# A change to a kernel

A Trainium2 kernel in raw Bass. Each change is traced through the code before it is run; then its result is given, and at the end why.

## The inputs

From the reference program:

~~~python
D_MODEL = 2048
BATCH = 1
SEQ = 256
DEPTH = 1
ROPE_THETA = 500000.0
NORM_EPS = 1e-6
BLOCK = 128
MAX_POS_OFFSET = 1024
MLA_HEADS = D_MODEL // 128
MLA_NOPE = 128
MLA_ROPE = 64
MLA_V = 128
MLA_QK = MLA_NOPE + MLA_ROPE
MLA_KV_RANK = D_MODEL // 4
MLA_WIDTH = MLA_HEADS * MLA_V
DIL_GROUPS = ((128, 1), (512, 4), (2048, 16))
DIL_N_GROUPS = 3
DIL_HEADS = D_MODEL // 256
DIL_HEAD_DIM = 128
DIL_ROT = DIL_HEAD_DIM // 4
DIL_WIDTH = DIL_HEADS * DIL_HEAD_DIM
DIL_QKV = 3 * DIL_N_GROUPS * DIL_WIDTH
IN_SIZES = (MLA_HEADS * MLA_QK, MLA_KV_RANK + MLA_ROPE, MLA_WIDTH, DIL_QKV, DIL_WIDTH, D_MODEL, D_MODEL)
IN_SPLITS = (3072, 3648, 5696, 14912, 15936, 17984)
IN_TOTAL = 20032
DEPTH_2 = 2
N_A_LAYERS = DEPTH_2 // 2
N_B_LAYERS = DEPTH_2 - N_A_LAYERS
HEAD_DIM = 128
N_HEADS = D_MODEL // HEAD_DIM
N_KV_A = 4
GROUP_A = N_HEADS // N_KV_A
IDX_HEADS = 16
IDX_DIM = 64
INDEX_TOPK = 256
PLE_DIM = 256
ROPE_THETA_2 = 10000.0
A_BLOCK = 64
B_BLOCK = 128
LN_EPS = 1e-5
def setup_inputs(seed=0):
    out = dict(first_inputs(seed))
    for name, value in second_inputs(seed + 1).items():
        if name != "x":
            out[name + "_2"] = value
    return out
def setup_inputs(seed=0):
    import zlib
    import numpy as np
    out = dict(_drawn_inputs(seed))
    spreads = {}
    factors = {'g_pre': 4.191, 'g_post': 5.315, 'g_kv': 8.0}
    for name, (base, spread) in spreads.items():
        noise = np.random.default_rng([zlib.crc32(name.encode()), seed]).standard_normal(out[name].shape)
        drawn = base * np.exp(spread * noise) if base else spread * noise
        out[name] = __import__('jax').numpy.asarray(drawn.astype(out[name].dtype))
    for name, factor in factors.items():
        out[name] = (out[name] * factor).astype(out[name].dtype)
    return out
~~~

## The kernel

This version passes the check below. Parts that the changes do not touch are left out, as marked.

~~~python
from contextlib import ExitStack
from collections import deque
import numpy as np
import concourse.bass as bass
from concourse import mybir
F32 = mybir.dt.float32
F32R = mybir.dt.float32r
I32 = mybir.dt.int32
ALU = mybir.AluOpType
ACT = mybir.ActivationFunctionType
AX = mybir.AxisListType.X
T = 256
# ... lines 13 to 53 left out
PARTIAL = (9, 2, 3, 4, 5, GATE0, 6, 7, 8)
# ... lines 55 to 146 left out
A0, A1, A2, A3 = 4, 5, 6, 7
# ... lines 148 to 211 left out
KIND = job_kinds()
# ... lines 213 to 271 left out
    runs, slots = {}, []
    def run(name, cols=512, operand="X", k0=0, k1=KT):
        runs[name] = (cols, operand, k0, k1)
# ... lines 275 to 351 left out
class Order:
    def __init__(self):
        self.plan = weight_plan()
        self.runs, self.slots = product_runs()
# ... lines 356 to 360 left out
        self.at = {x: s for s, x in enumerate(self.slots)}
# ... lines 362 to 374 left out
        self.home, self.before, self.nth = [], [], []
# ... lines 376 to 390 left out
        self.pair, turn, sums = {}, 0, 0
# ... lines 392 to 425 left out
    def counts(self):
        nth = {b: 1 for b in (3, A0, A1, A2, A3)}
        count = {"side": 4, "half": 0}
        self.fill, self.after, self.use, self.half = {}, {}, {}, {}
        self.nat, self.nat_before, self.seen_nat = {}, {}, []
        for kind, a, b in self.walk:
            if kind == "slot":
# ... lines 433 to 438 left out
                if self.slots[a][1] + 2 == self.runs[name][3]:
                    count["half"] += 1
                    self.half[name] = count["half"]
# ... lines 442 to 454 left out
def first_and_second_block(nc, i, out):
    o = Order()
    plan, slots, runs = o.plan, o.slots, o.runs
    fill, after, at, use = o.fill, o.after, o.at, o.use
    ctx = ExitStack()
    place = [0]
    for _, _, _, cols, _ in plan:
        place.append(place[-1] + 256 * cols)
    def sem(name):
        return ctx.enter_context(nc.semaphore(name))
    def sb(name, where, shape, dt=F32):
        return nc.alloc_sbuf_tensor_at(name, shape, dt, offset=where)
    P = [ctx.enter_context(nc.psum_tensor(f"G{n}", [128, 512], F32)) for n in range(4)]
    P += [ctx.enter_context(nc.psum_tensor(f"A{n}", [128, 512], F32)) for n in range(4)]
# ... lines 469 to 471 left out
    XH = sb("XH", 53376, [128, KT, T], F32R)
    XL = sb("XL", 69760, [128, KT, T], F32R)
    FT = sb("FT", 86144, [128, KT, T])
# ... lines 475 to 481 left out
    dil = sb("dil", 120448, [128, 9216])
# ... lines 483 to 488 left out
    sqx = dil[:, 0:4096].rearrange("p (k t) -> p k t", k=KT)
    spare = {n: dil[:, x:x + 1024].rearrange("p (h n) -> p h n", h=2) for n, x in zip(SPARED, (1024, 7744, 2048))}
    cs = dil[:, 4096:6144]
    rst = dil[:, 6656:6912]
    ang = dil[:, 6912:7200].rearrange("p (h f) -> p h f", h=2)
    turns = dil[:, 7200:7488].rearrange("p (h f) -> p h f", h=2)
    inv = dil[:, 7488:7632]
    cols_ = dil[:, 7632:7680]
    mods = dil[:, 7712:7744]
    crow = kept[0:1, 2:4].rearrange("p a h n -> p (a h n)")
    csil = small[:, 0:16]
    BH = sb("BH", 157312, [128, 8, T], F32R)
    BL = sb("BL", 165504, [128, 8, T], F32R)
    dqT = dil[:, 0:3072].rearrange("p (g h t) -> p g h t", g=3, h=4)
    dkT = dil[:, 3072:6144].rearrange("p (g h t) -> p g h t", g=3, h=4)
    dV = dil[:, 6144:9216].rearrange("p (g q n) -> p g q n", g=3, q=2)
    mqT = sb("mqT", 173696, [128, 6, T])
    mkT = sb("mkT", 179840, [128, 4, T])
# ... lines 507 to 510 left out
    rb = [sb(f"rb{n}", 197248 + 512 * n, [128, 128]) for n in range(2)]
    S1 = sb("S_", 198272, [128, 1536])
    PT1 = sb("PT_", 204416, [128, 1536])
    st1 = sb("st_", 210560, [128, 32])
# ... lines 515 to 520 stand in the diff
    Xn = sb("Xn", 173696, [128, 2, D])
    GG = sb("GG", 190080, [128, D])
    pT = sb("pT", 198272, [128, 4, T])
    accg = sb("accg", 202368, [128, D])
# ... lines 525 to 528 left out
    CP = sb("CP", 210560, [128, 3072])
    st2 = sb("st2", 222848, [128, 96])
    pen = sb("pen", 223232, [128, 384])
    kTa = dil[:, 0:1024].rearrange("p (h t) -> p h t", h=4)
    Va = dil[:, 1024:2048].rearrange("p (q n) -> p q n", q=2)
    qTa = dil[:, 2048:3072].rearrange("p (h t) -> p h t", h=4)
    Gd = [dil[:, 3072 + 1024 * n:4096 + 1024 * n].rearrange("p (q n) -> p q n", q=2) for n in range(2)]
    S2 = dil[:, 5120:6656]
    E2 = dil[:, 6656:8192]
    C2 = CP[:, 0:1536]
    PT2 = CP[:, 1536:3072]
    LB = CP[:, 0:D]
# ... lines 541 to 547 stand in the diff
    strict = masks[:, 1, :]
    ln_stats = small[:, 0:48].rearrange("p (h c s) -> p h c s", h=2, c=4)
    ln_mean = small[:, 48:52].rearrange("p (h s) -> p h s", h=2)
    raw_landed = [sem(f"raw_landed{n}") for n in range(NRAW + NADA + OPENING)]
    c_landed, cols_landed, inv_landed, pos_landed = sem("c_landed"), sem("cols_landed"), sem("inv_landed"), sem("pos_landed")
    x_landed = [sem(f"x_landed{n}") for n in range(4)]
    csil_landed, ident_landed, mask_landed = sem("csil_landed"), sem("ident_landed"), sem("mask_landed")
    gk_landed, gp_landed, gb_landed, x2_landed, pT_landed = (sem(f"{n}_landed") for n in ("gk", "gp", "gb", "x2", "pT"))
    strict_landed, lg_landed, lb_landed, pl_landed = (sem(f"{n}_landed") for n in ("strict", "lg", "lb", "pl"))
    spilled = {(layer, c): sem(f"spilled{layer}{c}") for layer in range(2) for c in range(4)}
    out_landed = [sem(f"out_landed{n}") for n in range(4)]
    slot_done, half_done, side_full, squares_summed = (sem(n) for n in ("slot_done", "half_done", "side_full", "squares_summed"))
    moved = [sem(f"moved_G{n}") for n in range(4)] + [sem(f"moved_A{n}") for n in range(4)]
    hi_done, lo_done, modulated, gated = (sem(n) for n in ("hi_done", "lo_done", "modulated", "gated"))
    x_hi, x_lo, side_hi, rows_made, rows_gp = (sem(n) for n in ("x_hi", "x_lo", "side_hi", "rows_made", "rows_gp"))
# ... lines 563 to 569 stand in the diff
    row_squared, rms_sum, rms_root, ln_var, ln_root, ln_ready, row_scaled, gained = (
        sem(n) for n in ("row_squared", "rms_sum", "rms_root", "ln_var", "ln_root", "ln_ready", "row_scaled", "gained"))
    log_made, decayed, ranked, penned = (sem(n) for n in ("log_made", "decayed", "ranked", "penned"))
    ple_added, vector_step, scalar_step = sem("ple_added"), sem("vector_step"), sem("scalar_step")
    def operand(name):
        return {"X": (XH, XL), "C": (CH, CL), "B": (BH, BL), "P": (None, None)}[runs[name][1]]
    def whole_operand(name):
# ... lines 577 to 589 stand in the diff
        if job[0] == "m":
            p = int(job[3])
            return (mqT[:, 3 * p:3 * p + 3, :] if job[2] == "q" else mkT[:, 2 * p:2 * p + 2, :]).rearrange("p h t -> p (h t)")
        if job[0:2] == "qi":
            c = int(job[2])
            return qiT[:, 3 * c:3 * c + (3, 3, 2)[c], :].rearrange("p h t -> p (h t)")
        return (qTa if job[1] == "q" else kTa)[:, :, :].rearrange("p h t -> p (h t)")
    def rope_parts(job):
        kind = KIND[job]
        if job == "kpe":
            return [(kpe[:, hf, 0:64].rearrange("p (h d) -> p h d", h=1), 0,
                     kpe[:, hf, 128:192].rearrange("p (h d) -> p h d", h=1), 1, R_MLA) for hf in range(2)]
# ... lines 602 to 614 left out
    def rope_views(job, hf):
        src, off, dst, heads, (f0, r) = rope_parts(job)[hf]
        late = KIND[job] == "qi" or job == "key" or job[0] in "ka"
        late = late and job != "kpe"
        width = 2 * r * heads
        x = src[:, :, off:off + 2 * r].rearrange("p h (s r) -> p h s r", s=2)
        ta = (rc if late else ra)[hf][:, 0:width].rearrange("p (h s r) -> p h s r", h=heads, s=2)
        tb = (rd if late else rb)[hf][:, 0:width].rearrange("p (h s r) -> p h s r", h=heads, s=2)
        c = cosT[:, hf, f0:f0 + r][:, None, None, :].to_broadcast([128, heads, 2, r])
        s = sinT[:, hf, f0:f0 + r][:, None, :].to_broadcast([128, heads, r])
        return x, ta, tb, c, s, dst.rearrange("p h (s r) -> p h s r", s=2)
    def shift_no(k):
        return next(o.ordinal[n] for n in range(len(plan)) if plan[n][0] == "ada"
# ... lines 628 to 633 stand in the diff
        return at[({"r1": "gd3", "r2": "aq3", "r3": "pg03", "r4": "bv3"}[job], 2 * j)]
    def last_slot(name):
        return at[(name, runs[name][3] - 2)]
    def ple_rows(job):
        return last_slot({"mx": "om3", "nx0": "oo3", "nx1": "oa3", "nx2": "ob3"}["mx" if job[:2] == "mx" else job])
    def mask_of(kind, qb, nk):
        return masks[:, kind, 128 * qb:128 * qb + nk]
# ... lines 641 to 647 left out
    def tensor_program():
        pe = nc.tensor
        def first_rows():
            pe.wait_ge(c_landed, 16)
            pe.wait_ge(ones_set, 1)
            for n in range(4):
                pe.matmul(P[A0 + n][:, :], ones[0:1, :], crow[:, 512 * n:512 * n + 512],
                          start=True, stop=True).then_inc(side_full, 1)
        def open_products():
            for kk in range(2):
                pe.wait_ge(h_ready, kk + 1)
                for x, n in enumerate(STARTED[:OPENING]):
# ... lines 660 to 673 left out
        def operand_ready(name, k):
# ... lines 675 to 680 left out
            elif name == "od0":
                for h in (k, k + 1):
                    bank, nth, _ = fill[(f"dil{h // 4}", 6 * (h % 4) + 5)][0]
# ... lines 684 to 699 left out
        def slot(s):
# ... lines 701 to 717 left out
            for kk, hf in ((0, 0), (1, 0), (0, 1), (1, 1)) if ends else ((0, 0), (0, 1), (1, 0), (1, 1)):
                k = k0 + kk
                acc = P[use[name][hf][0]][:, 0:cols]
                half = slice(hf * 128, (hf + 1) * 128)
                w = slice(kk * cols, (kk + 1) * cols)
                if s in o.whole:
                    ins = pe.matmul(acc, whole_operand(name)[:, k, half], raw[o.home[n]][:, w],
                                    start=(k == start), stop=(k == end - 1))
                else:
                    wh, wl = whi[o.rank[s] % NSPL][:, w], wlo[o.rank[s] % NSPL][:, w]
                    pe.matmul(acc, xh[:, k, half], wh, start=(k == start), stop=False)
                    pe.matmul(acc, xh[:, k, half], wl, start=False, stop=False)
                    ins = pe.matmul(acc, xl[:, k, half], wh, start=False, stop=(k == end - 1))
# ... lines 731 to 733 left out
        def transposes(f, srcs):
            bank, nth, _ = f
            pe.wait_ge(moved[bank], nth - 1)
            for n, a in enumerate(srcs):
                ins = pe.transpose(P[bank][0:a.shape[1], 128 * n:128 * n + 128], a, ident[:, :])
            ins.then_inc(side_full, 1)
        def rows_to_heads(job, step):
            kind, b = KIND[job], nat[o.nat[job]]
# ... lines 742 to 754 left out
            for n, f in enumerate(fill[(job, step)]):
                transposes(f, srcs[4 * n:4 * n + 4])
        def scores_wait(job):
            kind = KIND[job]
            if kind == "dil":
                jobs = [f"d{job[3]}{x}{g}" for g in range(3) for x in "qk"]
            elif job[0] == "m":
                jobs = [f"m{job[3]}{x}{p}" for x in "qk" for p in range(2)]
            elif kind == "att":
                jobs = ["ka", f"aq{job[3]}"] if job == "att0" else [f"aq{job[3]}"]
            else:
                jobs = [f"bq{job[2]}", f"bk{job[2]}"]
            for x in jobs:
                for bank, nth, _ in fill[(x, 0 if KIND[x] in ("copy", "mk") else 1)]:
                    pe.wait_ge(moved[bank], nth)
            if job == "mla0":
                bank, nth, _ = fill[("kpe", 2)][0]
                pe.wait_ge(moved[bank], nth)
        def scores(job, pairs):
            scores_wait(job)
            for bank, nth, _ in fill[(job, 0)]:
# ... lines 776 to 791 stand in the diff
            for bank, nth, _ in fill[(job, step - 1)]:
                pe.wait_ge(moved[bank], nth)
            for bank, nth, _ in fill[(job, step)]:
                pe.wait_ge(moved[bank], nth - 1)
            n = 0
            for qb in range(2):
                for h in range(4):
                    for kb in range(qb + 1):
                        ins = pe.matmul(P[A0 + qb][:, h * 128:(h + 1) * 128], PT[:, n * 128:(n + 1) * 128], v(h, kb),
                                        start=(kb == 0), stop=(kb == qb))
                        n += 1
                ins.then_inc(side_full, 1)
        def heads_turned(job, step, S, pv):
            rows = S[:, 0:1024].rearrange("p (q n) -> p q n", q=2)
            for bank, nth, _ in fill[(job, pv)]:
                pe.wait_ge(moved[bank], nth)
            for p, f in enumerate(fill[(job, step)]):
                transposes(f, [rows[:, qb, h * 128:(h + 1) * 128] for h in (2 * p, 2 * p + 1) for qb in range(2)])
# ... lines 810 to 817 stand in the diff
                weights_turned(job, step, S, 3)
            elif step == 5 and job[0] == "m":
                pe.wait_ge(mv_copied, after[(f"m{n}k1", 0, "mv_copied")])
                weighted_values(job, step, PT, lambda h, kb: mV[:, kb, h * 128:(h + 1) * 128])
            elif step == 5:
# ... lines 823 to 825 left out
                weighted_values(job, step, PT, lambda h, kb: Va[:, kb, n * 128:(n + 1) * 128])
            elif step == 7:
                heads_turned(job, step, S, 5)
        def stick(job, step):
            if step == 0:
                scores(job, lambda h, q, nk: [(qTa[:, h, q], kTa[:, h, 0:nk])])
            elif step == 8:
                weights_turned(job, step, S2, 7)
            elif step == 9:
                for bank, nth in use[f"bv{job[2]}"]:
                    pe.wait_ge(moved[bank], nth)
                weighted_values(job, step, PT2, lambda h, kb: Va[:, kb, h * 128:(h + 1) * 128])
            elif step == 11:
                heads_turned(job, step, S2, 9)
        def dilated(job, step):
            h, x = step // 6, step % 6
            f = fill[(job, step)]
            if x == 0:
                if h == 0:
                    scores_wait(job)
                for bank, nth, _ in f:
                    pe.wait_ge(moved[bank], nth - 1)
                for qb, g in [(a, b) for a in range(2) for b in range(3)]:
                    nk = 128 * (qb + 1)
                    bank, c = (A0, g * 128) if qb == 0 else ((A1, g * 256) if g < 2 else (A3, 0))
                    ins = pe.matmul(P[bank][:, c:c + nk], dqT[:, g, h, qb * 128:(qb + 1) * 128],
                                    dkT[:, g, h, 0:nk], start=True, stop=True)
                    if (qb, g) in ((0, 2), (1, 1), (1, 2)):
                        ins.then_inc(side_full, 1)
            elif x == 3:
                weights_turned(job, step, S1, step - 1)
            elif x == 4:
# ... lines 858 to 865 left out
                for n in range(9):
                    qb, g, kb = (0, n, 0) if n < 3 else (1, (n - 3) // 2, (n - 3) % 2)
                    ins = pe.matmul(P[A0][:, qb * 128:qb * 128 + 128], PT1[:, n * 128:(n + 1) * 128],
                                    dV[:, g, kb, h * 128:(h + 1) * 128], start=(n in (0, 3)), stop=(n in (2, 8)))
                ins.then_inc(side_full, 1)
# ... lines 871 to 874 left out
        def new_rows(job, step):
# ... lines 876 to 878 left out
            else:
                src, k = Xn, 2 * step
                part_job, c = f"np{job[2]}", step // 2
                pe.wait_ge(rows_made, after[(part_job, c, "rows_made")] + 4)
                if c and part_job != "np0":
# ... lines 884 to 902 stand in the diff
                if step == 1:
                    rows_to_heads(job, step)
            elif kind in ("copy", "mk"):
# ... lines 906 to 910 left out
            elif kind == "dil":
# ... lines 912 to 914 left out
            elif kind == "lat" and step == 2:
                b = nat[o.nat["kv0"]]
                pe.wait_ge(lat_normed, 1)
                for n, f in enumerate(fill[(job, step)]):
                    transposes(f, [b[:, hf, (2 * n + j) * 128:(2 * n + j + 1) * 128] for j in range(2) for hf in range(2)])
            elif kind == "kpe" and step == 2:
                pe.wait_ge(doubled, 1)
                transposes(fill[(job, step)][0], [kpe[:, hf, 128:256] for hf in range(2)])
# ... lines 923 to 925 left out
            elif kind == "topk" and fill[(job, step)]:
                index_scores(step)
            elif kind == "gg":
# ... lines 929 to 932 left out
                pe.matmul(P[bank][:, :], ones[:, :], accg[:, 512 * step:512 * step + 512],
                          start=True, stop=True).then_inc(side_full, 1)
            elif kind == "xr":
# ... lines 936 to 938 left out
                for n, f in enumerate(fill[(job, step)]):
# ... lines 940 to 943 left out
        for n in range(2):
            pe.wait_ge(sq_added, n + 1)
            for k in range(4):
                ins = pe.matmul(P[3][:, 0:T], ones[:, :], sqx[:, 8 * n + k, :], start=(n + k == 0), stop=(n + k == 4))
        ins.then_inc(squares_summed, 1)
        for _ in range(12):
            pe.matmul(P[2][:, 0:T], ones[:, :], sqx[:, 0, :], start=True, stop=True)
# ... lines 951 to 956 left out
    def scalar_program():
# ... lines 958 to 963 left out
        def squares(n):
            ac.wait_ge(x_landed[n], 16)
            s4 = slice(4 * n, 4 * n + 4)
            ac.activation(sqx[:, s4, :], FT[:, s4, :], ACT.Square).then_inc(squared, 1)
        def silu_of_c(n):
            ac.wait_ge(side_full, n + 1)
            ac.activation(cs[:, 512 * n:512 * n + 512], P[A0 + n][:, :], ACT.Silu).then_inc(moved[A0 + n], 1)
# ... lines 971 to 986 left out
        def product_done(name, hf):
            if hf == 0:
                ac.wait_ge(half_done, o.half[name])
            else:
                ac.wait_ge(slot_done, last_slot(name) + 1)
        def nat_room(name):
# ... lines 993 to 998 left out
            elif prev == "kv0":
                ac.wait_ge(side_full, fill[("lat", 2)][1][2])
            elif prev == "qi2":
                ac.wait_ge(side_full, fill[("key", 2)][0][2])
            elif kind == "mk":
                ac.wait_ge(side_full, fill[(prev, 0)][0][2])
                ac.wait_ge(mv_copied, after[(prev, 0, "mv_copied")])
            else:
                ac.wait_ge(side_full, fill[(prev, 0 if kind == "copy" else 1)][1][2])
# ... lines 1008 to 1031 left out
        def move_rows(name, dst, func=ACT.Copy):
            cols = runs[name][0]
            for hf in range(2):
                product_done(name, hf)
                bank = use[name][hf][0]
                ac.activation(dst[:, hf, 0:cols], P[bank][:, 0:cols], func).then_inc(moved[bank], 1)
        def move(name):
# ... lines 1039 to 1045 left out
            elif name == "kv1":
                b = nat[o.nat["kv0"]]
                for hf in range(2):
# ... lines 1049 to 1051 left out
                    ac.activation(kpe[:, hf, 0:64], P[bank][:, 224:288], ACT.Copy).then_inc(moved[bank], 1)
# ... lines 1053 to 1083 left out
        def move_part(name):
# ... lines 1085 to 1087 left out
            for hf in range(2):
                product_done(name, hf)
                bank = use[name][hf][0]
                dst = part[PARTIAL.index(n)][:, hf, :] if g == 0 else spare[n][:, hf, :]
                if g == 0 and hf == 0 and n in STARTED[-OPENING:]:
                    ac.wait_ge(slot_done, OPENING)
                ac.activation(dst, P[bank][:, :], ACT.Copy).then_inc(moved[bank], 1)
        def turned_rows(job, step, dst):
            bank, nth, no = fill[(job, step)][0]
            n = min(512, dst.shape[1])
            ac.wait_ge(side_full, no)
            ac.activation(dst[:, 0:n], P[bank][:, 0:n], ACT.Copy).then_inc(moved[bank], 1)
        def weights_moved(job, step, PT):
            for n in (0, 2):
                bank, nth, no = fill[(job, step)][n]
                w = min(512, PT.shape[1] - 512 * n) if KIND[job] != "dil" or n == 0 else 128
                ac.wait_ge(side_full, no)
                ac.activation(PT[:, 512 * n:512 * n + w], P[bank][:, 0:w], ACT.Copy).then_inc(moved[bank], 1)
        def heads_moved(job, step, tile0):
            bank, nth, no = fill[(job, step)][0]
            ac.wait_ge(side_full, no)
            ac.activation(FT[:, tile0:tile0 + 2, :], P[bank][:, :].rearrange("p (h n) -> p h n", h=2),
                          ACT.Copy).then_inc(moved[bank], 1)
        def exponentials(job, step):
            n, S, PT, st, scale = att_kind(job)
            qb = step - 2
# ... lines 1114 to 1120 stand in the diff
            ins.then_inc(exped, 1)
        def dilated(job, step):
            h, x = step // 6, step % 6
# ... lines 1124 to 1131 left out
            elif x == 5:
                bank, nth, no = fill[(job, step)][0]
                k = 4 * int(job[3]) + h
                ac.wait_ge(side_full, no)
                ac.activation(BH[:, k, :], P[bank][:, 0:256], ACT.Copy).then_inc(side_hi, 1)
        def stick(job, step):
            blocks = [slice(512 * m, 512 * m + 512) for m in range(3)]
            if step == 1:
                for m, sl in enumerate(blocks):
                    ac.wait_ge(moved[fill[(job, 0)][m][0]], fill[(job, 0)][m][1])
                    stick_step[m] = own(ac.activation(E2[:, sl], S2[:, sl], ACT.Abs))
            elif step == 2:
                for m, sl in enumerate(blocks):
                    ac.wait_ge(scalar_step, stick_step[m])
                    stick_step[m] = own(ac.activation(E2[:, sl], E2[:, sl], ACT.Exp, scale=-1.0))
            elif step == 3:
                for m, sl in enumerate(blocks):
# ... lines 1149 to 1157 left out
        def new_tiles(job, step):
            k = 4 * int(job[2]) + 2 * step if job[:2] == "mx" else 2 * step
            bank, nth, no = fill[(job, step)][0]
            ac.wait_ge(side_full, no)
# ... lines 1162 to 1173 left out
        def latent(step):
# ... lines 1175 to 1182 left out
            elif step == 2:
                for n, (bank, nth, no) in enumerate(fill[("lat", 2)]):
                    ac.wait_ge(side_full, no)
# ... lines 1186 to 1202 left out
        def piece(job, step):
# ... lines 1204 to 1213 left out
            elif kind == "att":
                n, S, PT, _, _ = att_kind(job)
# ... lines 1216 to 1234 left out
            elif kind == "silu":
                dst, name = (dG, "d0z") if job == "sd" else (mG[0], "m0z")
# ... lines 1237 to 1248 left out
            elif kind == "topk" and fill[(job, step)]:
                bank, nth, no = fill[(job, step)][0]
                ac.wait_ge(side_full, no)
# ... lines 1252 to 1289 left out
    def vector_program():
        ve = nc.vector
# ... lines 1292 to 1296 left out
        def take(n):
# ... lines 1298 to 1305 left out
            if kind == "ada":
                f = c0 // 128
                if o.ordinal[n] == 1:
                    ve.wait_ge(cols_landed, 16)
                    ve.wait_ge(moved[A3], 1)
# ... lines 1311 to 1318 left out
            dst = accg[:, c0 - 4096:c0 - 4096 + 512]
# ... lines 1320 to 1342 left out
        def norm_rows(k, n):
            ve.tensor_tensor(FT[:, k:k + n, :], FT[:, k:k + n, :],
                             rst[:, None, :].to_broadcast([128, n, T]), ALU.mult).then_inc(normed, 1)
# ... lines 1346 to 1349 left out
        def product_done(name, hf):
            if hf == 0:
                ve.wait_ge(half_done, o.half[name])
            else:
                ve.wait_ge(slot_done, last_slot(name) + 1)
        def nat_room(name):
            prev = o.nat_before[name]
            if prev == "kv0":
                ve.wait_ge(side_full, fill[("lat", 2)][1][2])
            elif prev is not None:
                ve.wait_ge(side_full, fill[(prev, 1)][1][2])
# ... lines 1361 to 1385 left out
        def move(name):
# ... lines 1387 to 1402 left out
            elif name[:2] == "om":
                c = int(name[2])
                for hf in range(2):
                    dst = GL[0][:, hf, 512 * c:512 * c + 512]
# ... lines 1407 to 1410 left out
                    ve.tensor_tensor(dst, P[bank][:, :], dst, ALU.mult).then_inc(moved[bank], 1)
# ... lines 1412 to 1426 left out
            elif name[:2] == "oo":
                c = int(name[2])
                s = slice(512 * c, 512 * c + 512)
# ... lines 1430 to 1474 left out
        def turned_rows(job, step, dst):
            bank, nth, no = fill[(job, step)][1]
            w = dst.shape[1] - 512
            ve.wait_ge(side_full, no)
            ve.tensor_copy(dst[:, 512:512 + w], P[bank][:, 0:w]).then_inc(moved[bank], 1)
        def weights_moved(job, step, PT):
            bank, nth, no = fill[(job, step)][1]
            ve.wait_ge(side_full, no)
            ve.tensor_copy(PT[:, 512:1024], P[bank][:, :]).then_inc(moved[bank], 1)
        def heads_moved(job, step, tile0):
            bank, nth, no = fill[(job, step)][1]
            ve.wait_ge(side_full, no)
            ve.tensor_copy(FT[:, tile0 + 2:tile0 + 4, :],
                           P[bank][:, :].rearrange("p (h n) -> p h n", h=2)).then_inc(moved[bank], 1)
        def attention(job, step):
            n, S, PT, st, scale = att_kind(job)
            if step == 1:
                if job == "att0":
# ... lines 1493 to 1507 stand in the diff
                                     ALU.mult).then_inc(negmaxed, 1)
            elif step == 3:
                ve.wait_ge(exped, after[(job, 3, "exped")])
# ... lines 1511 to 1513 left out
            elif step == 6:
                rows = S[:, 0:1024].rearrange("p (q n) -> p q n", q=2)
# ... lines 1516 to 1521 left out
                for qb in range(2):
                    bank, nth, no = fill[(job, 5)][qb]
                    ve.wait_ge(side_full, no)
# ... lines 1525 to 1532 left out
        def dilated(job, step):
            h, x = step // 6, step % 6
            u = int(job[3])
            if x == 1:
                if u == 0 and h == 0:
                    ve.wait_ge(mask_landed, 16)
                for f, so, w, g0, ng, m0 in zip(fill[(job, step - 1)], (0, 384, 896), (128, 256, 256), (1, 1, 3),
                                                (3, 2, 1), (0, 128, 128)):
                    ve.wait_ge(side_full, f[2])
                    ve.tensor_tensor(S1[:, so:so + ng * w].rearrange("p (g n) -> p g n", g=ng),
# ... lines 1543 to 1554 left out
            elif x == 4:
# ... lines 1556 to 1562 left out
                ve.wait_ge(side_full, no)
# ... lines 1564 to 1573 left out
        def stick(job, step):
            c = int(job[2])
            if step == 1:
                if c == 0:
                    ve.wait_ge(strict_landed, 16)
                for f, so, nh, nk, m0 in zip(fill[(job, 0)], (0, 512, 1024), (4, 2, 2), (128, 256, 256), (0, 128, 128)):
                    ve.wait_ge(side_full, f[2])
                    ve.scalar_tensor_tensor(
                        out=S2[:, so:so + 512].rearrange("p (h n) -> p h n", h=nh),
                        in0=P[f[0]][:, :].rearrange("p (h n) -> p h n", h=nh), scalar=128 ** -0.5,
                        in1=strict[:, m0:m0 + nk][:, None, :].to_broadcast([128, nh, nk]),
                        op0=ALU.mult, op1=ALU.add).then_inc(moved[f[0]], 1)
            elif step in (4, 5, 6):
                m = step - 4
                sl = slice(512 * m, 512 * m + 512)
# ... lines 1589 to 1593 left out
                for so in range(512 * m, 512 * m + 512, w):
                    back = E2[:, so:so + w][:, ::-1]
                    t = own(ve.tensor_tensor_scan(C2[:, so:so + w][:, ::-1], back, back, 0.0, ALU.add, ALU.max))
                ve.wait_ge(vector_step, t)
                ins = ve.tensor_tensor(S2[:, sl], S2[:, sl], C2[:, sl], ALU.subtract)
# ... lines 1599 to 1602 left out
            elif step == 10:
# ... lines 1604 to 1606 left out
                for qb in range(2):
                    bank, nth, no = fill[(job, 9)][qb]
                    ve.wait_ge(side_full, no)
                    ve.tensor_tensor(rows[:, qb, :], P[bank][:, :], Gd[c % 2][:, qb, :], ALU.mult).then_inc(moved[bank], 1)
            elif step == 11:
                heads_moved(job, step, 4 * c)
        def index_rows(step):
            qb = 0 if step < 8 else 1
# ... lines 1615 to 1626 stand in the diff
                    else:
                        ve.wait_ge(*sum_at)
                        ins = ve.scalar_tensor_tensor(out=w, in0=src, scalar=wi[:, qb, h:h + 1], in1=w,
                                                      op0=ALU.mult, op1=ALU.add)
                    if x < 512 // nk - 1:
                        sum_at[:] = vector_step, own(ins)
                    else:
                        ins.then_inc(ranked, 1)
                        sum_at[:] = ranked, after[("topk", step, "ranked")]
                return
            if step in (4, 16):
                ve.wait_ge(*sum_at)
                sum_at[:] = vector_step, own(ve.tensor_tensor(w, w, mask_of(0, qb, nk), ALU.add))
# ... lines 1640 to 1644 left out
            if step in (7, 19):
                p = pen[:, 128 * qb:128 * qb + nk]
# ... lines 1647 to 1649 left out
                ve.tensor_tensor(p, p, mask_of(0, qb, nk), ALU.add).then_inc(penned, 1)
# ... lines 1651 to 1656 left out
        def latent(step):
# ... lines 1658 to 1670 left out
            else:
                for n, (bank, nth, no) in enumerate(fill[("lat", 2)]):
# ... lines 1673 to 1675 left out
        def doubled_rows(job, step):
            b = kpe if job == "kpe" else nat[o.nat["qi2"]]
            x = 128 if job == "kpe" else 384
# ... lines 1679 to 1685 left out
            elif step == 1:
                ve.wait_ge(roped, after[(job, 0, "roped")])
                for hf in range(2):
                    ins = ve.tensor_copy(b[:, hf, x + 64:x + 128], b[:, hf, x:x + 64])
# ... lines 1690 to 1704 stand in the diff
            if step == 1:
                ve.wait_ge(pos_landed, 64)
                ve.wait_ge(inv_landed, 16)
# ... lines 1708 to 1726 left out
        def gate_rows(c):
            s = slice(512 * c, 512 * c + 512)
            bank, nth, no = fill[("gg", c)][0]
            ve.wait_ge(side_full, no)
# ... lines 1731 to 1746 left out
        def centred(c, hf):
            s = slice(512 * c, 512 * c + 512)
# ... lines 1749 to 1766 left out
        def new_rows(job, c):
            s = slice(512 * c, 512 * c + 512)
# ... lines 1769 to 1833 left out
        ve.tensor_scalar(rst, P[3][:, 0:T], 1.0 / D, EPS, ALU.mult, ALU.add).then_inc(moved[3], 1)
# ... lines 1835 to 1851 left out
    def gpsimd_program():
        gp = nc.gpsimd
# ... lines 1854 to 1871 left out
        def piece(job, step):
            kind = KIND[job]
            if kind in ("qk", "mq", "qi", "kpe", "key"):
                if step == 0:
                    rope(job)
            elif kind == "mk":
# ... lines 1878 to 1881 left out
                if m:
                    gp.wait_ge(side_full, fill[(f"mla{m - 1}", 5)][1][2])
# ... lines 1884 to 1889 left out
            elif kind == "p1":
# ... lines 1891 to 1894 left out
                gp.memset(kz[:, :, :], 0.0).then_inc(kz_set, 1)
# ... lines 1896 to 1903 left out
                gp.dma_start(pT[:, :, :], i["pT"]).then_inc(pT_landed, 16)
            elif kind == "p3":
                gp.wait_ge(rows_made, 8)
# ... lines 1907 to 1913 stand in the diff
                gp.dma_start(LB, i["ln_b_2"][step:step + 1, :].to_broadcast([128, D])).then_inc(lb_landed, 16)
            elif kind == "np" and job != "np0" and step:
                layer = int(job[2]) - 1
                s = slice(512 * step, 512 * step + 512)
# ... lines 1918 to 1935 left out
        gp.memset(ones[:, :], 1.0).then_inc(ones_set, 1)
# ... lines 1937 to 1977 left out
def kernel(**inputs):
# ... lines 1979 to 1984 left out
    given["xT"] = np.ascontiguousarray(np.asarray(inputs["x"])[0].reshape(T, KT, 128).transpose(2, 1, 0))
# ... lines 1986 to 2001 left out
~~~

## The check

Each version is built for the chip and then run in the instruction-level simulator with its race detector on. The run must end, and the outputs must be finite and agree with the reference within bounds. A version can fail by a data race, a semaphore race, a deadlock, NaN or inf, wrong values, a read of memory that it has not written, or a refusal by the build. The simulator fills memory that was never written with NaN and refuses most reads of bytes that still belong to an earlier tile.

## Change 1, to the kernel above

~~~diff
--- before.py
+++ after.py
@@ -515,6 +515,7 @@
     CH = sb("CH", 210688, [128, 4, T], F32R)
     CL = sb("CL", 214784, [128, 4, T], F32R)
     kz = sb("kz", 218880, [128, 2, T])
+    kr2 = sb("kr2", 220928, [128, T])[:, :]
     gk = PT1[:, 0:512]
     kpe = S1[:, 1024:1536].rearrange("p (h n) -> p h n", h=2)
     GL = [dil[:, 4096 * n:4096 * n + 4096].rearrange("p (q n) -> p q n", q=2) for n in range(2)]
@@ -541,7 +542,7 @@
     PL = CP[:, D:3072].rearrange("p (q n) -> p q n", q=2)
     LG = GG
     score_sum = C2[:, 0:512].rearrange("p (q t) -> p q t", q=2)
-    kzi = C2[:, 512:1024].rearrange("p (q t) -> p q t", q=2)
+    ki2 = C2[:, 512:768]
     qiT = FT[:, 8:16, :]
     wi = st2[:, 32:64].rearrange("p (h n) -> p h n", h=2)
     m8 = st2[:, 64:80].rearrange("p (h n) -> p h n", h=2)
@@ -563,7 +564,7 @@
     squared, sq_added, rst_root, normed, h_ready = (
         sem(n) for n in ("squared", "sq_added", "rst_root", "normed", "h_ready"))
     csil_done, ang_done, ang_abs, ang_cos, tables = (sem(n) for n in ("csil_done", "ang_done", "ang_abs", "ang_cos", "tables"))
-    ones_set, kz_set, kzi_set = sem("ones_set"), sem("kz_set"), sem("kzi_set")
+    ones_set, kz_set = sem("ones_set"), sem("kz_set")
     cos_done, roped, doubled, negmaxed, exped, silued, mv_copied = (
         sem(n) for n in ("cos_done", "roped", "doubled", "negmaxed", "exped", "silued", "mv_copied"))
     lat_squared, lat_sum, lat_root, lat_normed = (sem(n) for n in ("lat_squared", "lat_sum", "lat_root", "lat_normed"))
@@ -577,13 +578,15 @@
         return pT[:, 2 * int(name[2]):2 * int(name[2]) + 2, :] if name[:2] == "pe" else FT
     def heads4(b, hf):
         return b[:, hf, :].rearrange("p (h d) -> p h d", h=4)
-    def score_place(qb, h):
+    def score_place(qb, h, by_half):
         if qb == 0:
             return A0, h * 128, h * 128
+        if by_half:
+            return (A1, A3)[h % 2], (h // 2) * 256, 512 + (h % 2) * 512 + (h // 2) * 256
         return (A1, A3)[h // 2], (h % 2) * 256, 512 + h * 256
-    def head_tiles(S):
-        return [S[:, score_place(qb, h)[2] + 128 * kb:score_place(qb, h)[2] + 128 * kb + 128]
-                for qb in range(2) for h in range(4) for kb in range(qb + 1)]
+    def head_tiles(S, by_half):
+        at = [score_place(qb, h, by_half)[2] + 128 * kb for qb in range(2) for h in range(4) for kb in range(qb + 1)]
+        return [S[:, x:x + 128] for x in at]
     def transposed(job):
         if job[0] == "d":
             return (dqT, dkT)[job[2] == "k"][:, int(job[3])].rearrange("p h t -> p (h t)")
@@ -628,6 +631,9 @@
                     and plan[n][2] == 128 * (k if k < 2 else k | 1))
     def row_source(job):
         return {"kpe": "kv1", "key": "qi2", "lat": "kv1"}.get(job, job)
+    def index_heads(step):
+        g, n = (8 * (step // 2), 8) if step < 4 else (4 * ((step - 8) // 2), 4)
+        return range(g + step % 2, g + n, 2)
     def moved_count(name, hf):
         return use[name][hf]
     def tile_reader(job, j):
@@ -776,16 +782,38 @@
                 pe.wait_ge(moved[bank], nth - 1)
             for qb in range(2):
                 for h in range(4):
-                    bank, x, _ = score_place(qb, h)
+                    bank, x, _ = score_place(qb, h, False)
                     nk = 128 * (qb + 1)
                     ps = pairs(h, slice(qb * 128, qb * 128 + 128), nk)
                     for n, (l, r) in enumerate(ps):
                         ins = pe.matmul(P[bank][:, x:x + nk], l, r, start=(n == 0), stop=(n == len(ps) - 1))
                     if (qb, h) in ((0, 3), (1, 1), (1, 3)):
                         ins.then_inc(side_full, 1)
+        def latent_scores(job):
+            scores_wait(job)
+            for bank, nth, _ in fill[(job, 0)]:
+                pe.wait_ge(moved[bank], nth - 1)
+            q = slice(0, 128)
+            for h in range(4):
+                acc = P[A0][:, h * 128:(h + 1) * 128]
+                pe.matmul(acc, mqT[:, 3 * (h // 2) + h % 2, q], mkT[:, h, 0:128], start=True, stop=False)
+                ins = pe.matmul(acc, mqT[:, 3 * (h // 2) + 2, q], kz[:, h % 2, 0:128], start=False, stop=True)
+            ins.then_inc(side_full, 1)
+            q = slice(128, 256)
+            for pair in ((0, 1), (2, 3)):
+                for h in pair:
+                    bank, x, _ = score_place(1, h, True)
+                    pe.matmul(P[bank][:, x:x + 256], mqT[:, 3 * (h // 2) + h % 2, q], mkT[:, h, :], start=True, stop=False)
+                for h in pair:
+                    bank, x, _ = score_place(1, h, True)
+                    half = slice(64 * (h % 2), 64 * (h % 2) + 64)
+                    ins = pe.matmul(P[bank][:, x:x + 256], mqT[half, 3 * (h // 2) + 2, q], kr2[half, :],
+                                    start=False, stop=True)
+                    if h >= 2:
+                        ins.then_inc(side_full, 1)
         def weights_turned(job, step, S, count):
             pe.wait_ge(exped, after[(job, count, "exped")])
-            tiles = head_tiles(S) if KIND[job] != "dil" else [S[:, n * 128:(n + 1) * 128] for n in range(9)]
+            tiles = head_tiles(S, job[0] == "m") if KIND[job] != "dil" else [S[:, n * 128:(n + 1) * 128] for n in range(9)]
             for n, f in enumerate(fill[(job, step)]):
                 transposes(f, tiles[4 * n:4 * n + 4])
         def weighted_values(job, step, PT, v):
@@ -810,8 +838,7 @@
         def attention(job, step):
             n, S, PT, _, _ = att_kind(job)
             if step == 0 and job[0] == "m":
-                scores(job, lambda h, q, nk: [(mqT[:, 3 * (h // 2) + h % 2, q], mkT[:, h, 0:nk]),
-                                              (mqT[:, 3 * (h // 2) + 2, q], kz[:, h % 2, 0:nk])])
+                latent_scores(job)
             elif step == 0:
                 scores(job, lambda h, q, nk: [(qTa[:, h, q], kTa[:, n, 0:nk])])
             elif step == 4:
@@ -884,19 +911,25 @@
                     pe.wait_ge(rows_gp, after[(part_job, c, "rows_gp")])
             transposes(fill[(job, step)][0], [src[:, hf, (k + j) * 128:(k + j + 1) * 128] for j in range(2) for hf in range(2)])
         def index_scores(step):
-            qb, g = (0, 4 * step) if step < 4 else (1, 2 * (step - 8))
+            if step % 2:
+                return
+            qb = 0 if step < 4 else 1
             nk = 128 * (qb + 1)
             if step == 0:
                 for x in (("qi0", 1), ("qi1", 1), ("qi2", 1), ("key", 2)):
                     for bank, nth, _ in fill[x]:
                         pe.wait_ge(moved[bank], nth)
-            bank, nth, _ = fill[("topk", step)][0]
-            pe.wait_ge(moved[bank], nth - 1)
+            for r in range(2):
+                bank, nth, _ = fill[("topk", step + r)][0]
+                pe.wait_ge(moved[bank], nth - 1)
             for x in range(512 // nk):
-                h = g + x
-                ins = pe.matmul(P[bank][:, x * nk:(x + 1) * nk], qiT[:, h // 2, qb * 128:(qb + 1) * 128],
-                                kzi[:, h % 2, 0:nk], start=True, stop=True)
-            ins.then_inc(side_full, 1)
+                for r in range(2):
+                    h = index_heads(step + r)[x]
+                    half = slice(64 * r, 64 * r + 64)
+                    ins = pe.matmul(P[fill[("topk", step + r)][0][0]][:, x * nk:(x + 1) * nk],
+                                    qiT[half, h // 2, qb * 128:(qb + 1) * 128], ki2[half, 0:nk], start=True, stop=True)
+                    if x == 512 // nk - 1:
+                        ins.then_inc(side_full, 1)
         def piece(job, step):
             kind = KIND[job]
             if kind in ("qk", "mq", "qi"):
@@ -1114,7 +1147,7 @@
             nk = 128 * (qb + 1)
             ac.wait_ge(negmaxed, after[(job, 1, "negmaxed")] - 1 + qb)
             for h in range(4):
-                so = score_place(qb, h)[2]
+                so = score_place(qb, h, job[0] == "m")[2]
                 x = 4 * qb + h
                 ins = ac.activation(S[:, so:so + nk], S[:, so:so + nk], ACT.Exp, bias=st[:, 8 + x:9 + x], scale=scale,
                                     accum_out=st[:, 16 + x:17 + x])
@@ -1493,15 +1526,16 @@
                     ve.wait_ge(penned, 2)
                 for qb in range(2):
                     nk = 128 * (qb + 1)
-                    for h in range(4):
-                        bank, x, so = score_place(qb, h)
-                        f = fill[(job, 0)][0 if qb == 0 else 1 + h // 2]
-                        if qb == 0 and h == 0 or qb == 1 and h in (0, 2):
+                    heads = (0, 2, 1, 3) if qb and job[0] == "m" else (0, 1, 2, 3)
+                    for n, h in enumerate(heads):
+                        bank, x, so = score_place(qb, h, job[0] == "m")
+                        f = fill[(job, 0)][0 if qb == 0 else 1 + n // 2]
+                        if n == 0 or qb == 1 and n == 2:
                             ve.wait_ge(side_full, f[2])
                         mask = mask_of(0, qb, nk) if job[0] == "m" else pen[:, 128 * qb:128 * qb + nk]
                         ins = ve.tensor_tensor_reduce(S[:, so:so + nk], P[bank][:, x:x + nk], mask, 1.0, -3e38,
                                                       ALU.add, ALU.max, st[:, 4 * qb + h:4 * qb + h + 1])
-                        if qb == 0 and h == 3 or qb == 1 and h in (1, 3):
+                        if n == 3 or qb == 1 and n == 1:
                             ins.then_inc(moved[bank], 1)
                     ve.wait_ge(moved[f[0]], f[1])
                     ve.tensor_scalar(st[:, 8 + 4 * qb:12 + 4 * qb], st[:, 4 * qb:4 * qb + 4], -scale, None,
@@ -1615,12 +1649,10 @@
             nk = 128 * (qb + 1)
             w = score_sum[:, qb, 0:nk]
             if fill[("topk", step)]:
-                g = 4 * step if qb == 0 else 2 * (step - 8)
                 bank, nth, _ = fill[("topk", step)][0]
                 m = step % 2
                 ve.wait_ge(moved[bank], nth)
-                for x in range(512 // nk):
-                    h = g + x
+                for x, h in enumerate(index_heads(step)):
                     src = S2[:, 512 * m + x * nk:512 * m + (x + 1) * nk]
                     if h == 0:
                         ins = ve.tensor_scalar(w, src, wi[:, qb, 0:1], None, ALU.mult)
@@ -1690,15 +1722,12 @@
                 ins.then_inc(doubled, 1)
             else:
                 bank, nth, no = fill[(job, 2)][0]
-                dst = kz if job == "kpe" else kzi
                 ve.wait_ge(side_full, no)
                 if job == "kpe":
                     ve.wait_ge(kz_set, 1)
-                else:
-                    ve.wait_ge(kzi_set, 1)
-                for r in range(2):
-                    ins = ve.tensor_copy(dst[64 * r:64 * r + 64, r, :], P[bank][64 * r:64 * r + 64, 0:256])
-                ins.then_inc(moved[bank], 1)
+                    for r in range(2):
+                        ve.tensor_copy(kz[64 * r:64 * r + 64, r, :], P[bank][64 * r:64 * r + 64, 0:256])
+                ve.tensor_copy(kr2 if job == "kpe" else ki2, P[bank][:, 0:256]).then_inc(moved[bank], 1)
         def rotary(step):
             flat = "p h f -> p (h f)"
             af, kf = ang.rearrange(flat), turns.rearrange(flat)
@@ -1907,7 +1936,6 @@
                 gp.wait_ge(slot_done, last_slot("qi0") + 1)
                 gp.dma_start(strict, i["masks"][:, 4, :]).then_inc(strict_landed, 16)
                 gp.dma_start(LG[:, :], i["ln_g_2"][0:1, :].to_broadcast([128, D])).then_inc(lg_landed, 16)
-                gp.memset(kzi, 0.0).then_inc(kzi_set, 1)
             elif kind == "lb":
                 for f in fill[("st3", 11) if step else ("att3", 7)]:
                     gp.wait_ge(moved[f[0]], f[1])
~~~

### Trace

1. Hunks in order.
- `kr2`, [128, 256] fp32, is placed at 220928.
- `kzi` becomes `ki2 = C2[:, 512:768]`, and `kzi_set` goes.
- `score_place` and `head_tiles` gain `by_half`; `index_heads` is new.
- `latent_scores` replaces the `mla` use of `scores`, with banks A0, A1, A3.
- `weights_turned` and `exponentials` pass the new flag.
- `index_scores` fills two topk banks at each even step and returns on odd ones.
- The Vector max loop takes head order (0, 2, 1, 3) for `mla`; `index_rows` follows `index_heads`.
- `doubled_rows` writes `kr2` or `ki2`; the gpsimd memset of `kzi` goes.

2. Space for `kr2`. `kz` is 2·256·4 = 2048 bytes from 218880 and ends at 220928. `kr2` ends at 221952, below `st2` at 222848. It overlaps `CP` (210560 to 222848), at elements 2592 to 2848. `kz` sits at elements 2080 to 2592, so both lie in the same later views, `PT2` and `PL`. Could a second-block write to `CP` arrive while the last `mla` scores read `kr2`? PT2 is filled by `weights_moved`-style copies after PE transposes of the `att` and stick jobs. PE completes matmuls in program order, as the Trainium skill's TensorE page states, so those transposes' `side_full` implies that the `kr2` reads ended. The visible `LB` path waits on `moved` of `st3` or `att3` fills, also after those reads. The `PL` load's waits are left out.

3. Who fills `kr2`? For `kpe` step 2 PE transposes `kpe[:, hf, 128:256]`, giving 128 rows in columns 0 to 255. `doubled_rows` step 1 copies columns x to x+64 into x+64 to x+128, so both partition halves hold the same rotary key. Vector waits `side_full`, copies two `kz` halves, then all 128 rows into `kr2` with the increment of `moved[bank]`. `scores_wait("mla0")` waits `moved[bank]` at `nth`. Do the unmarked `kz` copies finish by then? VectorE is strict FIFO and its pipe empties before the next ordinary op starts, so the last copy's completion covers them. Input is one PSUM tensor, output SBUF, which is legal. One increment remains per fill, so the count stands.

4. `ki2` loses its wait on `kzi_set`. The memset cleared padding for a 128-row contraction; now each matmul reads only `ki2[half, 0:nk]`, all of it written by the 256-column copy. The bytes are 212608 to 213632, inside `CH` (210688 to 214784). Can the Vector write overtake a read of `CH`? Vector waits the `key` transpose's `side_full`, which follows PE's earlier `C` products in program order, and those waited for the `CH` writers. PE's topk reads wait `moved` for `("key", 2)`. The memset's removal also takes away a writer, so no gpsimd memset needs ordering here.

5. `latent_scores`, qb 0. Heads 0 to 3 write A0 columns 0, 128, 256, 384, each a full-K pair with `kz`, closing one group before the next starts. One `side_full` goes out.

6. qb 1. `score_place(1, h, True)` gives h0 (A1, 0, 512), h1 (A3, 0, 1024), h2 (A1, 256, 768), h3 (A3, 256, 1280). The first pair opens A1 and A3 once each. Then h0 adds partitions 0 to 63 into A1 and h1 adds 64 to 127 into A3. Both operands start on the same partition, 0 or 64, which are legal row tiles. Do two row tiles write one bank at once? The PSUM page of the Trainium skill says that collides, but the adjacent half-array matmuls go to A1 and A3. Does h2's `start=True` in A1 clear h0's bits mid-group? h0 was stopped earlier, and clearing bits leaves data. The same holds for h3 in A3.

7. Counts. The last matmuls of h2 and h3 each increment, so the order is A0, A1, A3, three in all as before. Vector's order 0, 2, 1, 3 waits `fill[1]` at n=0 for A1, releases A1 at n=1, waits `fill[2]` at n=2 for A3, releases A3 at n=3. For qb 0, n=0 waits and n=3 releases A0. The loop rebinds `n`, but step 1 uses no other `n`. The closing wait uses `f`, the last fill, with its own count.

8. Layout in S. The four 256-wide pieces tile 512 to 1536 without overlap. `exponentials` and `head_tiles` use the same flag for `mla`, and tiles are still listed by head, so `weighted_values` meets its n-th tile for the right head. Statistics stay at `4*qb + h`. `att` passes False everywhere and is unchanged. Lines 1511 to 1513 are left out; with a required third argument any unedited use of `score_place` would raise, so only printed uses count.

9. `index_heads`. Step 0: 0, 2, 4, 6. Step 1: 1, 3, 5, 7. Step 3: 9, 11, 13, 15. Step 8: 0, 2. Step 9: 1, 3. Step 15: 13, 15. Every head occurs once per qb, with head 0 first, so `tensor_scalar` still initialises the sum. PE uses `index_heads(step + r)[x]`, and h % 2 = r agrees with `half`. `qiT[half, h // 2]` is the correct head. Vector reads S2 at x·nk in the same order. Four or two blocks of nk fill 512 columns.

10. Row tiles in topk. Adjacent matmuls have r = 0 and 1 and go to the banks of steps `step` and `step + 1`. Are these different banks? If equal, `pe.wait_ge(moved[bank], nth - 1)` for r = 1 would wait for a move of the not yet written r = 0 fill, a deadlock. The assignment lies in lines 213 to 271, left out; `sums` and the two S2 halves `step % 2` do not decide it.

11. `side_full` order in topk. PE now issues both increments at the even step, on the last x, r = 0 then r = 1. The numbers in `fill` follow the walk. Would another job's fill between topk steps 2j and 2j+1 be released by the early increment? That would give its reader a stale bank. Whether the walk puts a fill there is also left out. With adjacent fills, the counts agree: even first, odd next. ACT's even copy can then proceed, and its wait for S2 half `m` involves an earlier step of the same half, unaffected by PE's earlier issue.

12. Forecast. The printed changes agree in values, counts, banks and operand legality. The riskiest access is the early fill of the odd topk bank. Its `moved[bank] >= nth - 1` wait covers reuse; the separate banks and adjacent counts rest on the omitted `Order`. No printed line shows a failure, so a pass is the likelier result, with a hang or a PSUM race as the residual risk.

Verdict before the run: it passes the check (chance of passing: 66 in 100).

### Result

The version passed the check. It also gave the right result on a Trainium2 chip.

## Why change 1 passed

A near version failed with a data race:

~~~text
PsumBankConflict: PSUM bank conflict (core 0): PE WRITE(A1) and the earlier PE WRITE(A1) both use PSUM bank 5, partitions 0-31, and nothing orders them: the earlier instruction is PE instruction #1689 and engine PE is only synchronized with PE instructions through #1652. PSUM collision: two Tensor Engine matmuls from different row tiles (stationary operands at SBUF partitions 0 and 64, tiling mode 64x128) write the same PSUM bank quadrant (partitions 0-127 and 0-127) without ordering. The PE array runs different row tiles of one tiling mode concurrently; on trn2 this is NRT error 1004 (PSUM_COLLISION) at 4 or more fp32 columns per matmul and silently wrong sums at 1-2 columns.
[cut]
~~~

From that version to this one (the hunks that bear on the fault; 3 others are left out):

~~~diff
--- before.py
+++ after.py
@@ -579,11 +579,13 @@
     def heads4(b, hf):
         return b[:, hf, :].rearrange("p (h d) -> p h d", h=4)
-    def score_place(qb, h):
+    def score_place(qb, h, by_half):
         if qb == 0:
             return A0, h * 128, h * 128
+        if by_half:
+            return (A1, A3)[h % 2], (h // 2) * 256, 512 + (h % 2) * 512 + (h // 2) * 256
         return (A1, A3)[h // 2], (h % 2) * 256, 512 + h * 256
-    def head_tiles(S):
-        return [S[:, score_place(qb, h)[2] + 128 * kb:score_place(qb, h)[2] + 128 * kb + 128]
-                for qb in range(2) for h in range(4) for kb in range(qb + 1)]
+    def head_tiles(S, by_half):
+        at = [score_place(qb, h, by_half)[2] + 128 * kb for qb in range(2) for h in range(4) for kb in range(qb + 1)]
+        return [S[:, x:x + 128] for x in at]
     def transposed(job):
         if job[0] == "d":
@@ -799,18 +801,18 @@
             ins.then_inc(side_full, 1)
             q = slice(128, 256)
-            for pair in ((0, 3), (1, 2)):
+            for pair in ((0, 1), (2, 3)):
                 for h in pair:
-                    bank, x, _ = score_place(1, h)
+                    bank, x, _ = score_place(1, h, True)
                     pe.matmul(P[bank][:, x:x + 256], mqT[:, 3 * (h // 2) + h % 2, q], mkT[:, h, :], start=True, stop=False)
                 for h in pair:
-                    bank, x, _ = score_place(1, h)
+                    bank, x, _ = score_place(1, h, True)
                     half = slice(64 * (h % 2), 64 * (h % 2) + 64)
                     ins = pe.matmul(P[bank][:, x:x + 256], mqT[half, 3 * (h // 2) + 2, q], kr2[half, :],
                                     start=False, stop=True)
-                    if pair == (1, 2):
+                    if h >= 2:
                         ins.then_inc(side_full, 1)
         def weights_turned(job, step, S, count):
             pe.wait_ge(exped, after[(job, count, "exped")])
-            tiles = head_tiles(S) if KIND[job] != "dil" else [S[:, n * 128:(n + 1) * 128] for n in range(9)]
+            tiles = head_tiles(S, job[0] == "m") if KIND[job] != "dil" else [S[:, n * 128:(n + 1) * 128] for n in range(9)]
             for n, f in enumerate(fill[(job, step)]):
                 transposes(f, tiles[4 * n:4 * n + 4])
~~~

The deciding rule stands in the message and in the Trainium skill's PSUM page: two matmuls from different row tiles of one tiling mode must not write the same bank × quadrant without ordering.

`latent_scores` takes its row tile from `half = slice(64 * (h % 2), 64 * (h % 2) + 64)`. This version keeps the case safe with `return (A1, A3)[h % 2], ...`. Heads 0 and 2 use partitions 0 to 63 and write only A1, heads 1 and 3 use 64 to 127 and write only A3. Within a job, neither bank therefore receives half-array matmuls from both row tiles. Earlier fills of those banks are ordered by `pe.wait_ge(moved[bank], nth - 1)`.

The near version chose the bank with `(A1, A3)[h // 2]`, so heads 0 and 1 shared A1 and heads 2 and 3 shared A3. Its pairs `((0, 3), (1, 2))` gave each pair two banks and two row tiles. Across the pairs, though, A1 got head 0 from partition 0 and head 1 from partition 64, with only head 1's full-array matmul written to A1 between. The message names A1 (bank 5) and row tiles 0 and 64. The two instructions are likely those two half-array matmuls. The checker did not accept what lay between as ordering.

The trace in hindsight. Step 6 decided it, but incompletely. It closes the collision because "the adjacent half-array matmuls go to A1 and A3". That also held inside each pair of the near version, which failed across pairs. The full reason is that bank and row tile both follow `h % 2`.

Step 3 is false at "its pipe empties before the next ordinary op starts": the VectorE page says an op that is not held starts earlier. The `kr2` copy is held, since its operands start in quadrant 0 after the `r = 1` copy's quadrant 2, so the conclusion stands.

Steps 2, 4, 10 and 11 leaned partly on left-out lines. The pass settles steps 10 and 11 in the simulator: distinct topk banks and matching counts. Step 12 named the topk fill as riskiest; the near failure was in `latent_scores`.

To carry over. When a change splits matmuls into half-array row tiles, list for each PSUM bank the row tile of every half-array matmul written between two synchronizations, not just of adjacent ones. Within one tiling mode, a bank × quadrant must keep to one row tile there.
